# Two transformer layers: two attention kinds, each followed by mixture of experts

A Trainium2 kernel in Tile, and a series of changes to it. Each change is traced through the code, then its result is given.

The kernel runs 256 tokens through two layers: an attention with three distance patterns, then one with compressed, selected and window branches, each followed by 16 routed experts. The large weight blocks arrive over `nc.sync` in the order of the list `stream`; `take()` hands out the next block and prefetches up to `st["ahead"]` further ones, limited by `st["cap"]`. Large tiles share tag `"u"` with 16 slots, while split weights and the experts' down weights share tag `"hl"` with four; PSUM banks are dealt out by `B`. `moe_round` gathers up to 64 tokens per expert with one-hot matmuls, runs the experts and scatters the result back into `r`; if an expert has more than 64 tokens, three overflow rounds run inside `tc.If`. Tile orders all engines by the tiles that they read and write, and returns a slot when the tile's last reader or writer has finished.

## The inputs

The reference program's inputs, by name, type and shape:

~~~text
x: float32 [1, 256, 1024]
a_w_in: float32 [1, 1024, 9216]
a_w_out: float32 [1, 1024, 1024]
b_w_kv: float32 [1024, 1536]
b_cmp_pos: float32 [2, 32, 64]
b_cmp_w1: float32 [2, 2048, 256]
b_cmp_b1: float32 [2, 256]
b_cmp_w2: float32 [2, 256, 64]
b_cmp_b2: float32 [2, 64]
b_w_q: float32 [1, 1024, 1072]
b_b_q: float32 [1, 1072]
b_w_out: float32 [1, 1024, 1024]
moe_w_router: float32 [2, 1024, 20]
moe_b_router: float32 [2, 20]
moe_w_gate_up: float32 [2, 16, 1024, 512]
moe_w_down: float32 [2, 16, 256, 1024]
ln_mix_g: float32 [2, 1024]
ln_mix_b: float32 [2, 1024]
ln_ffn_g: float32 [2, 1024]
ln_ffn_b: float32 [2, 1024]
~~~

## The kernel

This version passes the check below.

~~~python
import numpy as np
import concourse.bass as bass
import concourse.tile as tile
from concourse import mybir
from contextlib import ExitStack
F32 = mybir.dt.float32
F32R = mybir.dt.float32r
BF16 = mybir.dt.bfloat16
I32 = mybir.dt.int32
U32 = mybir.dt.uint32
CX = 2
AH1, AH2, AH3, AH4 = 7, 12, 4, 8
PL = 0
AF = mybir.ActivationFunctionType
ALU = mybir.AluOpType
AX = mybir.AxisListType
PSUM = bass.MemoryType.PSUM
P = 128
T = 256
D = 1024
NH = 16
HD = 64
NE = 16
CAP = 64
ALPHA = float((2.0 * 2) ** 0.25)
EPS = 1e-5
NEG = -1e30
TINY = 1e-30
SLOPE = [float(np.float32(2.0 ** (-8.0 * (h + 1) / 16))) for h in range(NH)]
PERM = np.array([4 * k + a for a in range(4) for k in range(64)])
def _pack(parts):
    off, cols, n = {}, [], 0
    for k, v in parts.items():
        v = np.asarray(v, np.float32)
        off[k] = (n, n + v.shape[1])
        n += v.shape[1]
        cols.append(v)
    return np.ascontiguousarray(np.concatenate(cols, 1)), off
def _constants():
    pr = np.arange(P)
    t = PERM
    c = {}
    c["ident"] = np.eye(P)
    c["tri"] = np.triu(np.ones((P, P)), 1)
    qs = np.zeros((P, 8))
    for pp in range(8):
        qs[:64, pp] = 0.125 / SLOPE[2 * pp]
        qs[64:, pp] = 0.125 / SLOPE[2 * pp + 1]
    c["qs"] = qs
    c["iota"] = np.broadcast_to(np.arange(1, CAP + 1), (P, CAP))
    c["wdesc"] = np.broadcast_to(np.arange(4, 0, -1), (P, 4))
    c["io16"] = np.broadcast_to(np.arange(16), (P, 16))
    c["hmask"] = pr[:, None] // 32 == np.arange(4)[None, :]
    rv = np.zeros((P, 2))
    bc = np.full((P, 2, 16), NEG)
    for tc in range(2):
        dd = (tc * P + pr)[:, None] - (np.arange(16) * 16 + 31)[None, :]
        bc[:, tc] = np.where((dd >= 0) & (np.arange(16)[None, :] < 15), -dd, NEG)
        rv[:, tc] = (tc * P + pr) >= 31
    c["rowv"] = rv
    c["bcmp"] = bc.reshape(P, 32)
    sel = np.zeros((P, 20))
    for k in range(4):
        for e in range(20):
            sel[32 * k + e, e] = 1
    c["lsel"] = sel
    ad = np.full((P, 2, 512), NEG)
    for qc in range(2):
        tq = t[qc * P : (qc + 1) * P][:, None]
        d0 = tq - t[None, :]
        ad[:, qc, 0:256] = np.where((d0 >= 0) & (d0 <= 128), -d0, NEG)
        d1 = tq - t[qc * P : (qc + 1) * P][None, :]
        ad[:, qc, 256:384] = np.where((d1 >= 0) & (d1 % 4 == 0), -d1, NEG)
        ad[:, qc, 384:512] = np.where((d1 >= 0) & (d1 % 16 == 0), -d1, NEG)
    d0 = pr[:, None] - pr[None, :]
    near = np.where(d0 >= 0, -d0, NEG)
    far = -(d0 + 128)
    return _pack(c), ad.reshape(P, 1024).astype(np.float32), np.concatenate([near, far, near], 1).astype(np.float32)
(CONST, COFF), ADIST, BDIST = _constants()
NCONST = CONST.shape[1]
NU = 16
NB = 32 + 256 + 256 + 384 + 64 + 1 + 9 + 384
def trunk(tc, A, out, stop=None, dbg=None):
    nc = tc.nc
    V = nc.vector
    S = nc.scalar
    with ExitStack() as ctx:
        cpool = ctx.enter_context(tc.tile_pool(name="cpool", bufs=1))
        up = ctx.enter_context(tc.tile_pool(name="up", bufs=NU))
        hlp = ctx.enter_context(tc.tile_pool(name="hlp", bufs=4))
        pp = ctx.enter_context(tc.tile_pool(name="pp", bufs=4))
        ptp = ctx.enter_context(tc.tile_pool(name="ptp", bufs=5))
        kp = ctx.enter_context(tc.tile_pool(name="kp", bufs=5))
        sm = ctx.enter_context(tc.tile_pool(name="sm", bufs=3))
        mp = ctx.enter_context(tc.tile_pool(name="mp", bufs=2))
        def U(shape, name, dt=F32):
            return up.tile(shape, dt, tag="u", name=name)
        def HL(shape, name, dt=F32R):
            return hlp.tile(shape, dt, tag="hl", name=name)
        psum = {t: ctx.enter_context(tc.tile_pool(name="ps" + t, bufs=n, space=PSUM)) for t, n in (("A", 2), ("Y", 1), ("R", 1), ("S", 2), ("T", 1), ("O", 1))}
        rot, turn = {}, {}
        def banks(**uses):
            for k, v in uses.items():
                rot[k] = v
                turn[k] = 0
        def B(use, shape, name):
            tag = rot[use][turn[use] % len(rot[use])]
            turn[use] += 1
            return psum[tag].tile(shape, F32, tag=tag, name=name)
        def cst(key):
            a, b = COFF[key]
            return cs[:, a:b]
        def mm(out, l, r, start, stop):
            nc.tensor.matmul(out, l, r, start=start, stop=stop)
        def mm3(out, lH, lL, rH, rL, first, last):
            mm(out, lH, rH, first, False)
            mm(out, lH, rL, False, False)
            mm(out, lL, rH, False, last)
        def splitT(dstH, dstL, src):
            S.copy(dstH, src)
            V.tensor_tensor(dstL, src, dstH.bitcast(F32), op=ALU.subtract)
        stream = []
        for i in range(4):
            for b in range(9):
                stream.append((A["a_win"][i, b], "u"))
        for i in range(4):
            stream.append((A["a_wout"][i], "u"))
        def experts(layer):
            for p in range(8):
                for e in (2 * p, 2 * p + 1):
                    stream.append((A["gu"][layer, e, 0], "u"))
                    stream.append((A["gu"][layer, e, 1], "u"))
                    stream.append((A["dn"][layer, e], "hl"))
        experts(0)
        for b in (0, 1):
            stream.append((A["wkv"][b], "u"))
        for b in range(2):
            for hf in range(2):
                stream.append((A["w1"][b, hf], "u"))
        for b in (2, 3, 4, 5):
            stream.append((A["wkv"][b], "u"))
        for g in range(4):
            stream.append((A["wq"][g], "u"))
        for i in range(4):
            stream.append((A["b_wout"][i], "u"))
        experts(1)
        st = {"next": 0, "loaded": [], "ahead": 5, "cap": 10**9}
        def load_to(n):
            while len(st["loaded"]) < min(n, len(stream)):
                src, kind = stream[len(st["loaded"])]
                pieces = 4 if len(st["loaded"]) == 0 else 1
                t = U([P, 2048], "w") if kind == "u" else HL([P, 2048], "wd", F32)
                for q in range(pieces):
                    s = slice(q * 2048 // pieces, (q + 1) * 2048 // pieces)
                    nc.sync.dma_start(t[:, s], src[:, s])
                st["loaded"].append(t)
        def take():
            i = st["next"]
            st["next"] += 1
            load_to(min(i + 1 + st["ahead"], max(i + 1, st["cap"])))
            t = st["loaded"][i]
            st["loaded"][i] = None
            return t
        def split(w, pieces=1, pool=0):
            h = HL([P, 2048], "wh")
            l = HL([P, 2048], "wl")
            for q in range(pieces):
                s = slice(q * 2048 // pieces, (q + 1) * 2048 // pieces)
                S.copy(h[:, s], w[:, s])
                if pool:
                    a = slice(0, 2048 - pool)
                    b = slice(2048 - pool, 2048)
                    nc.gpsimd.tensor_tensor(l[:, b], w[:, b], h[:, b].bitcast(F32), op=ALU.subtract)
                    V.tensor_tensor(l[:, a], w[:, a], h[:, a].bitcast(F32), op=ALU.subtract)
                else:
                    V.tensor_tensor(l[:, s], w[:, s], h[:, s].bitcast(F32), op=ALU.subtract)
            return h, l
        cs = cpool.tile([P, NCONST], F32, name="cs")
        x = U([P, 2, D], "x")
        S.dma_start(cs[:, 0:P], A["cst"][:, 0:P])
        nc.sync.dma_start(x[:, 0], A["x"][0])
        nc.sync.dma_start(x[:, 1], A["x"][1])
        load_to(1)
        S.dma_start(cs[:, P:], A["cst"][:, P:])
        ident = cst("ident")
        adist_t = U([P, 1024], "adist")
        load_to(3)
        S.dma_start(adist_t, A["adist"])
        banks(A="AAYR", S="S", T="T", O="O")
        aH = U([P, 8, T], "xTH", F32R)
        aL = U([P, 8, T], "xTL", F32R)
        for c in range(2):
            for g in range(2):
                ps = B("A", [P, 4, P], "xps")
                for k in range(4):
                    kc = 4 * g + k
                    nc.tensor.transpose(ps[:, k], x[:, c, kc * P : (kc + 1) * P], ident)
                splitT(aH[:, 4 * g : 4 * g + 4, c * P : (c + 1) * P], aL[:, 4 * g : 4 * g + 4, c * P : (c + 1) * P], ps)
        def projT(w, aH, aL):
            ps = B("A", [P, 2, T], "psT_")
            wh, wl = [t.rearrange("p (k c) -> p k c", k=8) for t in w]
            for j in range(2):
                s = slice(j * P, (j + 1) * P)
                for k in range(8):
                    mm3(ps[:, j], wh[:, k, s], wl[:, k, s], aH[:, k], aL[:, k], k == 0, k == 7)
            return ps
        def projN(w, aH, aL):
            ps = B("A", [P, 2, T], "psN_")
            wh, wl = [t.rearrange("p (k c) -> p k c", k=8) for t in w]
            for j in range(2):
                s = slice(j * P, (j + 1) * P)
                for k in range(8):
                    mm3(ps[:, j], aH[:, k, s], aL[:, k, s], wh[:, k], wl[:, k], k == 0, k == 7)
            return ps
        def a_proj(i):
            q = U([P, 3, 2, T], "q")
            k = U([P, 3, 2, T], "k")
            v = U([P, 3, 2, T], "v")
            for g in range(3):
                for s in range(3):
                    w = split(take(), pieces=4 if i == g == s == 0 else 1)
                    if s == 0:
                        ps = projT(w, aH, aL)
                        for j in range(2):
                            S.activation(q[:, g, j], ps[:, j], AF.Copy, scale=cst("qs")[:, 2 * i + j : 2 * i + j + 1])
                    elif s == 1:
                        ps = projT(w, aH, aL)
                        V.tensor_copy(k[:, g], ps)
                    else:
                        ps = projN(w, aH, aL)
                        S.copy(v[:, g], ps)
            return q, k, v
        adist = adist_t.rearrange("p (c n) -> p c n", c=2)
        def a_attn(i, qkv, oH, oL, qc):
            q, k, v = qkv
            qs = slice(qc * P, (qc + 1) * P)
            po = B("O", [P, 2, P], "po")
            for pr in range(2):
                p = pp.tile([P, 2, 512], F32, tag="p", name="p")
                sc = [B("S", [P, 512], "sc") for hh in range(2)]
                for g, (c0, c1, ks) in enumerate(((0, 256, slice(0, 256)), (256, 384, qs), (384, 512, qs))):
                    for hh in range(2):
                        r = slice(64 * hh, 64 * hh + 64)
                        mm(sc[hh][:, c0:c1], q[r, g, pr, qs], k[r, g, pr, ks], True, True)
                for hh in range(2):
                    h = 4 * i + 2 * pr + hh
                    nm = sm.tile([P, 1], F32, tag="nm", name="nm")
                    l = sm.tile([P, 1], F32, tag="l", name="l")
                    V.tensor_tensor_reduce(out=p[:, hh], in0=sc[hh], in1=adist[:, qc], scale=-SLOPE[h], scalar=3e38, op0=ALU.add, op1=ALU.min, accum_out=nm)
                    S.activation(p[:, hh], p[:, hh], AF.Exp, bias=nm, scale=-1.0, accum_out=l)
                    V.reciprocal(l, l)
                    V.tensor_scalar(p[:, hh], p[:, hh], l, None, op0=ALU.mult)
                for hh in range(2):
                    pt = B("T", [P, 4, P], "pt")
                    for b in range(4):
                        nc.tensor.transpose(pt[:, b], p[:, hh, b * P : (b + 1) * P], ident)
                    pT = ptp.tile([P, 4, P], F32, tag="pT", name="pT")
                    if hh == 0:
                        S.copy(pT, pt)
                    else:
                        V.tensor_copy(pT, pt)
                    cols = slice(128 * pr + 64 * hh, 128 * pr + 64 * hh + 64)
                    for b, (g, kc) in enumerate(((0, 0), (0, 1), (1, qc), (2, qc))):
                        mm(po[64 * hh : 64 * hh + 64, pr], v[:, g, kc, cols], pT[:, b], b == 0, b == 3)
            splitT(oH[:, 2 * i : 2 * i + 2, qs], oL[:, 2 * i : 2 * i + 2, qs], po)
        def dump(ap):
            nc.sync.dma_start(dbg, ap)
        class OutProj:
            def __init__(self, tags):
                self.bank = [[B(t, [P, 512], "mix") for n in range(2)] for t in tags]
                self.w = {}
            def part(self, i, cs, keep=False):
                wh, wl = self.w.pop(i) if i in self.w else split(take())
                if keep:
                    self.w[i] = (wh, wl)
                for c in cs:
                    s = slice(c * P, (c + 1) * P)
                    for k2 in range(2):
                        k = 2 * i + k2
                        for n in range(2):
                            o = k2 * D + n * 512
                            mm3(self.bank[c][n], oH[:, k, s], oL[:, k, s], wh[:, o : o + 512], wl[:, o : o + 512], k == 0, k == 7)
            def add(self, c, h):
                for n in range(2):
                    s = slice(n * 512, (n + 1) * 512)
                    V.scalar_tensor_tensor(h[:, c, s], h[:, c, s], ALPHA, self.bank[c][n], op0=ALU.mult, op1=ALU.add)
        def load_ln(which, layer):
            t = U([P, 2, D], "lngb")
            nc.sync.dma_start(t[:, 0], A["ln_%s_g" % which][layer].partition_broadcast(P))
            nc.sync.dma_start(t[:, 1], A["ln_%s_b" % which][layer].partition_broadcast(P))
            return t
        def norm(r, h, gb):
            st = sm.tile([P, 2, 6], F32, tag="st", name="st")
            for n in range(2):
                V.bn_stats(st[:, n], r[:, n * 512 : (n + 1) * 512])
            mv = sm.tile([P, 2], F32, tag="mv", name="mv")
            V.bn_aggr(mv, st)
            ve = sm.tile([P, 1], F32, tag="ve", name="ve")
            yi = sm.tile([P, 1], I32, tag="yi", name="yi")
            y = sm.tile([P, 1], F32, tag="y", name="y")
            y2 = sm.tile([P, 1], F32, tag="y2", name="y2")
            V.tensor_scalar(ve, mv[:, 1:2], EPS, None, op0=ALU.add)
            V.tensor_scalar(yi, ve.bitcast(I32), -0.5, 1597463007.0, op0=ALU.mult, op1=ALU.add)
            y0 = yi.bitcast(F32)
            for n in range(3):
                V.tensor_mul(y2, ve, y0)
                V.tensor_scalar(y2, y2, y0, -0.5, op0=ALU.mult, op1=ALU.mult)
                V.scalar_tensor_tensor(y, y2, 1.5, y0, op0=ALU.add, op1=ALU.mult)
                y0 = y
            for n in range(2):
                s = slice(n * 512, (n + 1) * 512)
                V.scalar_tensor_tensor(h[:, s], r[:, s], mv[:, 0:1], gb[:, 0, s], op0=ALU.subtract, op1=ALU.mult)
                V.scalar_tensor_tensor(h[:, s], h[:, s], y, gb[:, 1, s], op0=ALU.mult, op1=ALU.add)
        tri = cpool.tile([P, P], BF16, name="tri")
        nc.gpsimd.tensor_copy(tri, cst("tri"))
        ones = cpool.tile([P, P], BF16, name="ones")
        nc.gpsimd.memset(ones, 1.0)
        iota = cst("iota")
        wrs = []
        for layer in range(2):
            wr = cpool.tile([P, 8, 32], F32, name="wr%d" % layer)
            nc.gpsimd.memset(wr, 0.0)
            S.dma_start(wr[:, :, 0:20], A["wr"][layer])
            wrs.append(wr)
        brs = cpool.tile([P, 2, 20], F32, name="brs")
        S.dma_start(brs, A["moe_b_router"].partition_broadcast(P))
        def transposeT(h, c, evac):
            for g in range(2):
                ps = B("S", [P, 4, P], "hps")
                for k in range(4):
                    kc = 4 * g + k
                    nc.tensor.transpose(ps[:, k], h[:, c, kc * P : (kc + 1) * P], ident)
                evac(g, ps)
        def route(layer, h, c, cc, sel):
            wr = wrs[layer]
            hT = pp.tile([P, 8, P], F32, tag="p", name="hT")
            transposeT(h, c, lambda g, ps: S.copy(hT[:, 4 * g : 4 * g + 4], ps))
            lt = B("T", [P, P], "lt")
            for k in range(8):
                b = 32 * (k % 4)
                mm(lt[b : b + 32], wr[:, k], hT[:, k], k < 4, k >= 4)
            ls = kp.tile([P, P], F32, tag="k", name="ls")
            V.tensor_copy(ls, lt)
            lg = B("O", [P, 20], "lg")
            mm(lg, ls, cst("lsel"), True, True)
            L = mp.tile([P, 20], F32, tag="L", name="L")
            V.tensor_add(L, lg, brs[:, layer])
            gm = sm.tile([P, 4], F32, tag="gm", name="gm")
            s4 = sm.tile([P, 4], F32, tag="s4", name="s4")
            V.tensor_reduce(gm[:, 0:1], L[:, 0:4], AX.X, ALU.max)
            V.scalar_tensor_tensor(s4, L[:, 0:4], gm[:, 0:1], cst("wdesc"), op0=ALU.is_equal, op1=ALU.mult)
            V.tensor_reduce(gm[:, 1:2], s4, AX.X, ALU.max)
            V.tensor_scalar(s4, s4, gm[:, 1:2], NEG, op0=ALU.not_equal, op1=ALU.mult)
            em = mp.tile([P, 16], F32, tag="em", name="em")
            V.tensor_tensor(em.rearrange("p (g e) -> p g e", g=4), L[:, 4:20].rearrange("p (g e) -> p g e", g=4), s4.unsqueeze(2).to_broadcast([P, 4, 4]), op=ALU.add)
            ev = sm.tile([P, 8], F32, tag="ev", name="ev")
            ei = sm.tile([P, 8], U32, tag="ei", name="ei")
            V.max(ev, em)
            V.max_index(ei, ev, em)
            o12 = mp.tile([P, 2, 16], F32, tag="o12", name="o12")
            V.tensor_tensor(o12, cst("io16").unsqueeze(1).to_broadcast([P, 2, 16]), ei[:, 0:2].unsqueeze(2).to_broadcast([P, 2, 16]), op=ALU.is_equal)
            V.tensor_add(sel[:, c], o12[:, 0], o12[:, 1])
            def weights():
                wt = sm.tile([P, 4], F32, tag="wt", name="wt")
                ex = sm.tile([P, 4], F32, tag="ex", name="ex")
                V.tensor_scalar(wt[:, 0:1], gm[:, 0:1], -1.0, None, op0=ALU.mult)
                S.activation(ex, L[:, 0:4], AF.Exp, bias=wt[:, 0:1], scale=1.0, accum_out=wt[:, 1:2])
                V.tensor_sub(wt[:, 2:3], ev[:, 1:2], ev[:, 0:1])
                S.activation(wt[:, 2:3], wt[:, 2:3], AF.Exp)
                V.scalar_tensor_tensor(wt[:, 1:2], wt[:, 2:3], 1.0, wt[:, 1:2], op0=ALU.add, op1=ALU.mult)
                V.reciprocal(wt[:, 1:2], wt[:, 1:2])
                V.tensor_mul(wt[:, 3:4], wt[:, 2:3], wt[:, 1:2])
                V.tensor_scalar(o12[:, 0], o12[:, 0], wt[:, 1:2], None, op0=ALU.mult)
                V.scalar_tensor_tensor(cc[:, c], o12[:, 1], wt[:, 3:4], o12[:, 0], op0=ALU.mult, op1=ALU.add)
            return weights
        def moe_round(layer, hH, hL, r, pos, cc, io, first, hook=None, weights=None, buf=None):
            for qd in range(4):
                es = slice(4 * qd, 4 * qd + 4)
                oh = ptp.tile([P, 2, 4, CAP], F32R, tag="pT", name="oh")
                for c in range(2):
                    V.tensor_tensor(oh[:, c], io.unsqueeze(1).to_broadcast([P, 4, CAP]), pos[:, c, es].unsqueeze(2).to_broadcast([P, 4, CAP]), op=ALU.is_equal)
                if qd == 0 and weights:
                    for w in weights:
                        w()
                xg = U([P, 8, 256], "xg") if first else buf["xg"]
                for k2 in range(4):
                    ps = B("A", [P, 2, 256], "gps")
                    for kk in range(2):
                        k = 2 * k2 + kk
                        n = 0
                        for hx in (hH, hL):
                            for c in range(2):
                                mm(ps[:, kk], hx[:, c, k * P : (k + 1) * P], oh[:, c].rearrange("p e s -> p (e s)"), n == 0, n == 3)
                                n += 1
                    if k2 % 2 == 0:
                        S.copy(xg[:, 2 * k2 : 2 * k2 + 2], ps)
                    else:
                        V.tensor_copy(xg[:, 2 * k2 : 2 * k2 + 2], ps)
                C = ptp.tile([P, 2, 4, CAP], F32, tag="pT", name="C")
                for c in range(2):
                    nc.gpsimd.tensor_tensor(C[:, c], oh[:, c].bitcast(F32), cc[:, c, es].unsqueeze(2).to_broadcast([P, 4, CAP]), op=ALU.mult)
                ohT = ptp.tile([P, 2, T], F32R, tag="pT", name="ohT")
                yH = U([P, 2, D], "yH", F32R) if first else buf["yH"]
                yL = U([P, 2, D], "yL", F32R) if first else buf["yL"]
                for j in range(2):
                    pair = 2 * qd + j
                    ct = B("T", [P, T], "ct")
                    Cf = C.rearrange("p c e s -> p c (e s)")
                    for c in range(2):
                        nc.tensor.transpose(ct[:, c * P : (c + 1) * P], Cf[:, c, j * P : (j + 1) * P], ident)
                    V.tensor_scalar(ohT[:, j], ct, 0.0, None, op0=ALU.not_equal)
                    junk = kp.tile([P, T], F32, tag="k", name="junk")
                    cslot = sm.tile([P, 1], F32, tag="cslot", name="cslot")
                    S.activation(junk, ct, AF.Copy, scale=0.5, accum_out=cslot)
                    wd = []
                    G = B("S", [P, 512], "G")
                    def gate_up(wg, ees):
                        for k in range(8):
                            for ee, w in zip(ees, wg):
                                mm(G[64 * ee : 64 * ee + 64], xg[:, k, j * P + 64 * ee : j * P + 64 * ee + 64], w[k // 4][:, (k % 4) * 512 : (k % 4 + 1) * 512], k == 0, k == 7)
                    if first:
                        wg = []
                        for ee in range(2):
                            wg.append([take(), take()])
                            wd.append(take())
                        gate_up(wg, (0, 1))
                    else:
                        for ee in range(2):
                            e = 2 * pair + ee
                            w = buf["w"]
                            wd.append(buf["wd"][ee])
                            for z, src in ((w[0], A["gu"][layer, e, 0]), (w[1], A["gu"][layer, e, 1]), (wd[ee], A["dn"][layer, e])):
                                nc.sync.dma_start(z, src)
                            gate_up([w], (ee,))
                    sil = kp.tile([P, 256], F32, tag="k", name="sil")
                    S.activation(sil, G[:, 0:256], AF.Tanh, scale=0.5)
                    V.scalar_tensor_tensor(sil, sil, 1.0, G[:, 0:256], op0=ALU.add, op1=ALU.mult)
                    hid = kp.tile([P, 256], F32, tag="k", name="hid")
                    V.scalar_tensor_tensor(hid, sil, cslot, G[:, 256:512], op0=ALU.mult, op1=ALU.mult)
                    ht = B("O", [P, 2, P], "ht")
                    for f in range(2):
                        nc.tensor.transpose(ht[:, f], hid[:, f * P : (f + 1) * P], ident)
                    hidT = kp.tile([P, 2, P], F32, tag="k", name="hidT")
                    S.copy(hidT, ht)
                    for n in range(2):
                        Y = B("A", [P, 512], "Y")
                        for f in range(2):
                            for ee in range(2):
                                s = slice(64 * ee, 64 * ee + 64)
                                o = f * D + n * 512
                                mm(Y[s], hidT[:, f, s], wd[ee][:, o : o + 512], f == 0, f == 1)
                        splitT(yH[:, j, n * 512 : (n + 1) * 512], yL[:, j, n * 512 : (n + 1) * 512], Y)
                if hook and qd == 2:
                    hook()
                for c in range(2):
                    for n in range(2):
                        s = slice(n * 512, (n + 1) * 512)
                        ps = B("A", [P, 512], "sps")
                        m = 0
                        for j in range(2):
                            for yy in (yH, yL):
                                mm(ps, ohT[:, j, c * P : (c + 1) * P], yy[:, j, s], m == 0, m == 3)
                                m += 1
                        f = ALPHA if (first and qd == 0) else 1.0
                        V.scalar_tensor_tensor(r[:, c, s], r[:, c, s], f, ps, op0=ALU.mult, op1=ALU.add)
        def moe(layer, r, prep, hook, tail):
            hH = U([P, 2, D], "hH", F32R)
            hL = U([P, 2, D], "hL", F32R)
            cc = mp.tile([P, 2, NE], F32, tag="cc", name="cc")
            sel = mp.tile([P, 2, NE], BF16, tag="sel", name="sel")
            weights = []
            for c in range(2):
                prep(c)
                weights.append(route(layer, r, c, cc, sel))
                for n in range(2):
                    s = slice(n * 512, (n + 1) * 512)
                    S.copy(hH[:, c, s], r[:, c, s])
            rk = B("O", [P, 3, NE], "rk")
            mm(rk[:, 0], tri, sel[:, 0], True, True)
            mm(rk[:, 1], ones, sel[:, 0], True, False)
            mm(rk[:, 1], tri, sel[:, 1], False, True)
            mm(rk[:, 2], ones, sel[:, 0], True, False)
            mm(rk[:, 2], ones, sel[:, 1], False, True)
            pos = mp.tile([P, 2, NE], F32, tag="pos", name="pos")
            V.scalar_tensor_tensor(pos, rk[:, 0:2], 1.0, sel, op0=ALU.add, op1=ALU.mult)
            cm = sm.tile([P, 1], F32, tag="cm", name="cm")
            cmi = sm.tile([P, 1], I32, tag="cmi", name="cmi")
            def late():
                for c in range(2):
                    for n in range(2):
                        s = slice(n * 512, (n + 1) * 512)
                        V.tensor_tensor(hL[:, c, s], r[:, c, s], hH[:, c, s].bitcast(F32), op=ALU.subtract)
                for w in weights:
                    w()
                V.tensor_reduce(cm, rk[:, 2], AX.X, ALU.max)
                V.tensor_copy(cmi, cm)
            moe_round(layer, hH, hL, r, pos, cc, iota, True, hook, [late])
            tail()
            mx = nc.values_load(cmi[0:1, 0:1], min_val=0, max_val=T)
            with tc.If(mx > CAP):
                buf = {"xg": U([P, 8, 256], "xg"), "yH": U([P, 2, D], "yH", F32R), "yL": U([P, 2, D], "yL", F32R), "w": [U([P, 2048], "w") for n in range(2)], "wd": [HL([P, 2048], "wd", F32) for n in range(2)]}
                for rnd in range(1, 4):
                    io = sm.tile([P, CAP], F32, tag="io", name="io")
                    V.tensor_scalar(io, iota, float(CAP * rnd), None, op0=ALU.add)
                    moe_round(layer, hH, hL, r, pos, cc, io, False, buf=buf)
                tail()
        oH = U([P, 8, T], "oTH", F32R)
        oL = U([P, 8, T], "oTL", F32R)
        cur = a_proj(0)
        for i in range(3):
            for qc in range(2):
                a_attn(i, cur, oH, oL, qc)
            cur = a_proj(i + 1)
        a_attn(3, cur, oH, oL, 0)
        gb = load_ln("mix", 0)
        op = OutProj("AA")
        st["ahead"] = AH1
        st["cap"] = 42
        for i in range(3):
            op.part(i, (0, 1))
        op.part(3, (0,), keep=True)
        st["cap"] = 40 + 48 + CX
        load_to(40 + AH2)
        op.add(0, x)
        a_attn(3, cur, oH, oL, 1)
        op.part(3, (1,))
        op.add(1, x)
        if stop == "mix":
            for c in range(2):
                norm(x[:, c], x[:, c], gb)
            dump(x)
            return
        st["ahead"] = AH2
        gbs = {}
        def prep(c, r=x, gb=gb):
            norm(r[:, c], r[:, c], gb)
        def tail0():
            if "h" not in gbs:
                gbs["h"] = (U([P, 2, D], "h1"), U([P, 8, T], "hTH", F32R), U([P, 8, T], "hTL", F32R))
            h, hTH, hTL = gbs["h"]
            for c in range(2):
                norm(x[:, c], h[:, c], gbs["ffn"])
                def evac(g, ps):
                    vH = hTH[:, 4 * g : 4 * g + 4].rearrange("p q (k a) -> p q a k", a=4)
                    vL = hTL[:, 4 * g : 4 * g + 4].rearrange("p q (k a) -> p q a k", a=4)
                    for a_ in range(2):
                        splitT(vH[:, :, 2 * c + a_], vL[:, :, 2 * c + a_], ps[:, :, 64 * a_ : 64 * a_ + 64])
                transposeT(h, c, evac)
        def hook0():
            gbs["ffn"] = load_ln("ffn", 0)
        moe(0, x, prep, hook0, tail0)
        h, hTH, hTL = gbs["h"]
        if stop == "moe":
            dump(h)
            return
        banks(A="A", S="SSY", T="TR", O="O")
        aH, aL = hTH, hTL
        st["cap"] = 10**9
        st["ahead"] = AH3
        bm = U([P, NB], "bm")
        S.dma_start(bm, A["bm"])
        o = [0]
        def piece(n):
            o[0] += n
            return bm[:, o[0] - n : o[0]]
        posT = piece(32).rearrange("p (b j) -> p b j", b=2)
        b1 = piece(256)
        w2 = piece(256).rearrange("p (b f d) -> p b f d", b=2, f=2)
        wgt = piece(384).rearrange("p (k n) -> p k n", k=8)
        b2v = piece(64)
        b2k = piece(1)
        bq = piece(9)
        bdist = piece(384)
        F = []
        for br in range(2):
            ps = projT(split(take(), pool=PL), aH, aL)
            Ft = U([P, 2, 520], "F")
            nc.gpsimd.memset(Ft[:, :, 512:520], 0.0)
            for g in range(4):
                for par in range(2):
                    src = ps[64 * (g % 2) : 64 * (g % 2) + 64, g // 2].rearrange("p (n j q) -> p q n j", j=8, q=2)[:, par]
                    rows = slice(64 * par, 64 * par + 64)
                    for ver in range(2):
                        V.tensor_tensor(
                            Ft[rows, ver, 128 * g : 128 * g + 128].rearrange("p (n j) -> p n j", j=8),
                            src,
                            posT[rows, br, 8 * ver : 8 * ver + 8].unsqueeze(1).to_broadcast([64, 16, 8]),
                            op=ALU.add,
                        )
            F.append(Ft)
        w1 = [[take() for hf in range(2)] for br in range(2)]
        hd = B("S", [P, 256], "hd")
        for jj in range(16):
            for br in range(2):
                mm(hd[64 * br : 64 * br + 64], F[br][:, jj // 8, jj : jj + 505 : 8], w1[br][jj // 8][:, (jj % 8) * 256 : (jj % 8 + 1) * 256], jj == 0, jj == 15)
        hs = kp.tile([P, 256], F32, tag="k", name="hs")
        V.tensor_add(hs, hd, b1)
        hz = kp.tile([P, 256], F32, tag="k", name="hz")
        V.tensor_mul(hz, hs, hs)
        V.tensor_scalar(hz, hz, 0.044715, 1.0, op0=ALU.mult, op1=ALU.add)
        V.tensor_mul(hz, hz, hs)
        S.activation(hz, hz, AF.Tanh, scale=float(np.sqrt(2 / np.pi)))
        V.scalar_tensor_tensor(hs, hz, 1.0, hs, op0=ALU.add, op1=ALU.mult)
        V.tensor_scalar(hs, hs, 0.5, None, op0=ALU.mult)
        hps = B("T", [P, 2, P], "hps2")
        for f in range(2):
            nc.tensor.transpose(hps[:, f], hs[:, f * P : (f + 1) * P], ident)
        hT = kp.tile([P, 2, P], F32, tag="k", name="chT")
        V.tensor_copy(hT, hps)
        hrep = U([P, 2, 4, 4, 32], "hrep")
        nc.gpsimd.memset(hrep, 0.0)
        for f in range(2):
            for j in range(4):
                nc.gpsimd.tensor_copy(hrep[:, f, :, j, 0:16], hT[:, f, 64:128].rearrange("p (g n) -> p g n", g=4))
        Kt = [U([P, 3, 528], "Kt", F32R) for n in range(3)]
        KH = [Kt[g // 3][:, g % 3] for g in range(4)]
        KL = [Kt[(4 + g) // 3][:, (4 + g) % 3] for g in range(4)]
        lo, hi = slice(0, 64), slice(64, 128)
        kc_ps = B("O", [64, 64], "kc_ps")
        for f in range(2):
            mm(kc_ps, w2[:, 0, f], hT[:, f, 0:64], f == 0, f == 1)
        kcs = sm.tile([64, 4, 16], F32, tag="kcs", name="kcs")
        V.tensor_scalar(kcs, kc_ps.rearrange("p (g n) -> p g n", g=4), b2k[0:64], None, op0=ALU.add)
        kcH = sm.tile([64, 4, 16], F32R, tag="kcH", name="kcH")
        S.copy(kcH, kcs)
        for g in range(4):
            for rows in (lo, hi):
                nc.gpsimd.tensor_copy(KH[g][rows, 256:272], kcH[:, g].bitcast(F32))
                nc.gpsimd.tensor_tensor(KL[g][rows, 256:272], kcs[:, g], kcH[:, g].bitcast(F32), op=ALU.subtract)
        VV = U([P, 2048], "VV")
        VB = VV[:, 0:1024].rearrange("p (b c n) -> p b c n", b=2, c=2)
        VC = VV[:, 1024:2048].rearrange("p (g j d) -> p g j d", g=4, j=4)
        hm = cst("hmask")
        for g in range(4):
            vc_ps = B("O", [P, 64], "vc_ps")
            for f in range(2):
                mm(vc_ps, hrep[:, f, g].rearrange("p j n -> p (j n)"), w2[:, 1, f], f == 0, f == 1)
            vcs = mp.tile([P, 64], F32, tag="vcs", name="vcs")
            V.tensor_add(vcs, vc_ps, b2v)
            nc.gpsimd.tensor_tensor(VC[:, g], vcs.unsqueeze(1).to_broadcast([P, 4, 64]), hm.unsqueeze(2).to_broadcast([P, 4, 64]), op=ALU.mult)
        for br in range(2):
            ps = projT(split(take(), pool=PL), aH, aL)
            for g in range(4):
                src = ps[64 * (g % 2) : 64 * (g % 2) + 64, g // 2].rearrange("p (c n) -> p c n", c=2)
                if br == 0:
                    dst = [K[g][:, 0:256].rearrange("p (c n) -> p c n", c=2) for K in (KH, KL)]
                    pieces = [(dst[0][:, 1], dst[1][:, 1], src[:, 0]), (dst[0][:, 0], dst[1][:, 0], src[:, 1])]
                else:
                    dst = [K[g][:, 272:528].rearrange("p (c n) -> p c n", c=2) for K in (KH, KL)]
                    pieces = [(dst[0], dst[1], src)]
                for dH, dL, s_ in pieces:
                    S.copy(dH[lo], s_)
                    S.copy(dH[hi], s_)
                    V.tensor_tensor(dL[lo], s_, dH[lo].bitcast(F32), op=ALU.subtract)
                    V.tensor_tensor(dL[hi], s_, dH[hi].bitcast(F32), op=ALU.subtract)
            ps = projN(split(take(), pool=PL), aH, aL)
            S.copy(VB[:, br], ps)
        wgH = HL([P, 8, P], "wgH")
        wgL = HL([P, 8, P], "wgL")
        zsrc = bm[:, 0:640].rearrange("p (a b) -> p a b", a=8)
        nc.gpsimd.tensor_scalar(wgH[:, :, 48:128], zsrc, 0.0, None, op0=ALU.mult)
        nc.gpsimd.tensor_scalar(wgL[:, :, 48:128], zsrc, 0.0, None, op0=ALU.mult)
        S.copy(wgH[:, :, 0:48], wgt)
        V.tensor_tensor(wgL[:, :, 0:48], wgt, wgH[:, :, 0:48].bitcast(F32), op=ALU.subtract)
        gp = B("A", [P, T], "gp")
        for k in range(8):
            mm3(gp, wgH[:, k], wgL[:, k], aH[:, k], aL[:, k], k == 0, k == 7)
        gT = kp.tile([64, T], F32, tag="k", name="gT")
        V.tensor_scalar(gT, gp[0:64], bq[0:64, 8:9], None, op0=ALU.add)
        gx = B("T", [P, 2, 64], "gx")
        for c in range(2):
            nc.tensor.transpose(gx[:, c], gT[:, c * P : (c + 1) * P], ident[0:64, 0:64])
        gates = mp.tile([P, 2, 3, 16], F32, tag="gates", name="gates", bufs=1)
        gf = gates.rearrange("p c b h -> p c (b h)")
        S.activation(gf, gx[:, :, 0:48], AF.Exp, scale=-1.0)
        V.tensor_scalar(gf, gf, 1.0, None, op0=ALU.add)
        V.reciprocal(gf, gf)
        rowv = cst("rowv")
        for c in range(2):
            V.tensor_scalar(gates[:, c, 0], gates[:, c, 0], rowv[:, c : c + 1], None, op0=ALU.mult)
        def b_q(g):
            ps = projT(split(take(), pool=PL), aH, aL)
            qS = U([P, 4, T], "qS", F32R)
            for pr in range(2):
                j = 2 * g + pr
                q = kp.tile([P, T], F32, tag="k", name="q")
                V.tensor_scalar(q, ps[:, pr], bq[:, j : j + 1], cst("qs")[:, j : j + 1], op0=ALU.add, op1=ALU.mult)
                S.copy(qS[lo, 2 * pr], q[lo])
                S.copy(qS[hi, 2 * pr + 1], q[hi])
                V.tensor_tensor(qS[hi, 2 * pr], q[lo], qS[lo, 2 * pr].bitcast(F32), op=ALU.subtract)
                V.tensor_tensor(qS[lo, 2 * pr + 1], q[hi], qS[hi, 2 * pr + 1].bitcast(F32), op=ALU.subtract)
            return qS
        bcmp = cst("bcmp").rearrange("p (c n) -> p c n", c=2)
        def b_attn(g, qS, oH, oL):
            for c in range(2):
                qs = slice(c * P, (c + 1) * P)
                nk = 128 * (c + 1)
                pc = mp.tile([P, 4, 32], F32, tag="pc", name="pc")
                nc.gpsimd.memset(pc, 0.0)
                ptiles = []
                for pr in range(2):
                    p = pp.tile([P, 2, 512], F32, tag="p", name="p")
                    ptiles.append(p)
                    nm = sm.tile([P, 3, 2], F32, tag="nmb", name="nmb")
                    l = sm.tile([P, 3, 2], F32, tag="lb", name="lb")
                    for hh in range(2):
                        hl = 2 * pr + hh
                        hg = 4 * g + hl
                        s0 = B("S", [P, 512], "s0")
                        if c == 0:
                            for n, K in enumerate((KH, KL)):
                                mm(s0[:, 0:272], qS[:, hl, qs], K[g][:, 128:400], n == 0, n == 1)
                            slc, cmp_, win = s0[:, 0:128], s0[:, 128:144], s0[:, 144:272]
                            bs, bw = bdist[:, 0:128], bdist[:, 0:128]
                        else:
                            s1 = B("S", [P, 512], "s1")
                            for n, K in enumerate((KH, KL)):
                                mm(s0[:, 0:272], qS[:, hl, qs], K[g][:, 0:272], n == 0, n == 1)
                            for n, K in enumerate((KH, KL)):
                                mm(s1[:, 0:256], qS[:, hl, qs], K[g][:, 272:528], n == 0, n == 1)
                            slc, cmp_, win = s0[:, 0:256], s0[:, 256:272], s1[:, 0:256]
                            bs, bw = bdist[:, 0:256], bdist[:, 128:384]
                        pq = p[:, hh]
                        for b, (dst, src, bias) in enumerate(((pc[:, hl, 0:16], cmp_, bcmp[:, c]), (pq[:, 0:nk], slc, bs), (pq[:, 256 : 256 + nk], win, bw))):
                            V.tensor_tensor_reduce(out=dst, in0=src, in1=bias, scale=-SLOPE[hg], scalar=3e38, op0=ALU.add, op1=ALU.min, accum_out=nm[:, b, hh : hh + 1])
                            S.activation(dst, dst, AF.Exp, bias=nm[:, b, hh : hh + 1], scale=-1.0, accum_out=l[:, b, hh : hh + 1])
                    V.tensor_scalar(l, l, TINY, None, op0=ALU.max)
                    V.reciprocal(l, l)
                    V.tensor_mul(l, l, gates[:, c, :, 4 * g + 2 * pr : 4 * g + 2 * pr + 2])
                    for hh in range(2):
                        hl = 2 * pr + hh
                        V.tensor_scalar(pc[:, hl, 0:16], pc[:, hl, 0:16], l[:, 0, hh : hh + 1], None, op0=ALU.mult)
                        V.tensor_scalar(p[:, hh, 0:nk], p[:, hh, 0:nk], l[:, 1, hh : hh + 1], None, op0=ALU.mult)
                        V.tensor_scalar(p[:, hh, 256 : 256 + nk], p[:, hh, 256 : 256 + nk], l[:, 2, hh : hh + 1], None, op0=ALU.mult)
                pct = B("T", [P, P], "pct")
                nc.tensor.transpose(pct, pc.rearrange("p j n -> p (j n)"), ident)
                pcT = mp.tile([P, P], F32, tag="pcT", name="pcT")
                S.copy(pcT, pct)
                po = B("O", [P, 2, P], "po")
                for pr in range(2):
                    for hh in range(2):
                        hl = 2 * pr + hh
                        pt = B("T", [P, 4, P], "ptb")
                        blocks = [(0, 0, 0), (1, 0, 256)] if c == 0 else [(0, 1, 0), (0, 0, 128), (1, 0, 256), (1, 1, 384)]
                        for b, (_, _, o_) in enumerate(blocks):
                            nc.tensor.transpose(pt[:, b], ptiles[pr][:, hh, o_ : o_ + P], ident)
                        pT = ptp.tile([P, 4, P], F32, tag="pT", name="pTb")
                        nb = len(blocks)
                        if hh == 0:
                            S.copy(pT[:, 0:nb], pt[:, 0:nb])
                        else:
                            V.tensor_copy(pT[:, 0:nb], pt[:, 0:nb])
                        po_ = po[64 * hh : 64 * hh + 64, pr]
                        for b, (br, kc, _) in enumerate(blocks):
                            mm(po_, VB[:, br, kc, 64 * g : 64 * g + 64], pT[:, b], b == 0, False)
                        mm(po_, VC[:, g, hl], pcT, False, True)
                for pr in range(2):
                    vH = oH[:, 2 * g + pr].rearrange("p (a k) -> p a k", a=4)[:, :, 32 * c : 32 * c + 32]
                    vL = oL[:, 2 * g + pr].rearrange("p (a k) -> p a k", a=4)[:, :, 32 * c : 32 * c + 32]
                    splitT(vH, vL, po[:, pr].rearrange("p (k a) -> p a k", a=4))
        oH = U([P, 8, T], "obTH", F32R)
        oL = U([P, 8, T], "obTL", F32R)
        cur = b_q(0)
        for g in range(4):
            b_attn(g, cur, oH, oL)
            if g < 3:
                cur = b_q(g + 1)
        st["ahead"] = AH4
        gb = load_ln("mix", 1)
        op = OutProj("AS")
        op.part(0, (0, 1))
        op.part(1, (0, 1))
        op.part(2, (0,), keep=True)
        op.part(3, (0,), keep=True)
        op.add(0, h)
        op.part(2, (1,))
        op.part(3, (1,))
        op.add(1, h)
        if stop == "mixb":
            for c in range(2):
                norm(h[:, c], h[:, c], gb)
            dump(h)
            return
        banks(A="AAYR", S="S", T="T", O="O")
        st["ahead"] = AH2
        def prep1(c, gb=gb):
            norm(h[:, c], h[:, c], gb)
        def tail1():
            if "h2" not in gbs:
                gbs["h2"] = U([P, 2, D], "h2")
            for c in range(2):
                norm(h[:, c], gbs["h2"][:, c], gbs["ffn"])
        def hook1():
            gbs["ffn"] = load_ln("ffn", 1)
        moe(1, h, prep1, hook1, tail1)
        for c in range(2):
            nc.sync.dma_start(out[c], gbs["h2"][:, c])
def layout(inp):
    f = lambda a: np.ascontiguousarray(np.asarray(a))
    o = {}
    x = np.asarray(inp["x"])[0]
    o["x"] = f(x[PERM].reshape(2, P, D))
    o["cst"] = CONST
    o["adist"] = ADIST
    w = np.asarray(inp["a_w_in"])[0].reshape(8, P, 9, 4, 256)
    o["a_win"] = f(w.transpose(3, 2, 1, 0, 4)).reshape(4, 9, P, 2048)
    def rows(w, n):
        return f(np.asarray(w).reshape(n, 2, P, D).transpose(0, 2, 1, 3)).reshape(n, P, 2048)
    o["a_wout"] = rows(np.asarray(inp["a_w_out"])[0], 4)
    o["b_wout"] = rows(np.asarray(inp["b_w_out"])[0], 4)
    o["wkv"] = f(np.asarray(inp["b_w_kv"]).reshape(8, P, 6, 256).transpose(2, 1, 0, 3)).reshape(6, P, 2048)
    wq = np.asarray(inp["b_w_q"])[0]
    o["wq"] = f(wq[:, :1024].reshape(8, P, 4, 256).transpose(2, 1, 0, 3)).reshape(4, P, 2048)
    o["w1"] = f(np.asarray(inp["b_cmp_w1"]).reshape(2, 2, 8, P, 256).transpose(0, 1, 3, 2, 4)).reshape(2, 2, P, 2048)
    bm = np.zeros((P, NB), np.asarray(inp["x"]).dtype)
    bq = np.asarray(inp["b_b_q"])[0]
    n = 0
    for a in (
        np.asarray(inp["b_cmp_pos"]).reshape(2, 16, P).transpose(2, 0, 1).reshape(P, 32),
        np.repeat(np.asarray(inp["b_cmp_b1"]), 64, axis=0),
        np.asarray(inp["b_cmp_w2"]).reshape(2, 2, P, 64).transpose(2, 0, 1, 3).reshape(P, 256),
        wq[:, 1024:].reshape(8, P, 48).transpose(1, 0, 2).reshape(P, 384),
        np.broadcast_to(np.asarray(inp["b_cmp_b2"])[1], (P, 64)),
        np.asarray(inp["b_cmp_b2"])[0].reshape(64, 1),
        bq[:1024].reshape(8, P).T,
        bq[1024:].reshape(48, 1),
        BDIST,
    ):
        bm[: a.shape[0], n : n + a.shape[1]] = a
        n += a.shape[1]
    o["bm"] = bm
    o["wr"] = f(np.asarray(inp["moe_w_router"]).reshape(2, 8, P, 20).transpose(0, 2, 1, 3))
    o["moe_b_router"] = f(inp["moe_b_router"])
    o["gu"] = f(np.asarray(inp["moe_w_gate_up"]).reshape(2, NE, 2, 4, P, 512).transpose(0, 1, 2, 4, 3, 5)).reshape(2, NE, 2, P, 2048)
    o["dn"] = f(np.asarray(inp["moe_w_down"]).reshape(2, NE, 2, P, D).transpose(0, 1, 3, 2, 4)).reshape(2, NE, P, 2048)
    for n in ("ln_mix_g", "ln_mix_b", "ln_ffn_g", "ln_ffn_b"):
        o[n] = f(inp[n])
    return o
def kernel(**inputs):
    import concourse.bacc as _bacc
    from concourse.bass_utils import run_bass_kernel_spmd as _run
    arrs = layout(inputs)
    nc = _bacc.Bacc("TRN2", target_bir_lowering=False, num_devices=1)
    aps, arrays = {}, {}
    for name, a in arrs.items():
        arrays["in_" + name] = a
        aps[name] = nc.dram_tensor("in_" + name, a.shape, mybir.dt.from_np(a.dtype), kind="ExternalInput").ap()
    out = nc.dram_tensor("out_0", (2, P, D), F32, kind="ExternalOutput").ap()
    with tile.TileContext(nc) as tc:
        trunk(tc, aps, out)
    r = _run(nc, [arrays], core_ids=[0])
    rows = r.results[0]["out_0"].reshape(T, D)
    res = np.empty((1, T, D), rows.dtype)
    res[0, PERM] = rows
    return res
~~~

## The check

Each version is built for the chip and then run in the instruction-level simulator with its race detector on. The run must end, and the outputs must be finite and agree with the reference within bounds. A version can fail by a data race (a PSUM bank conflict among them), a semaphore race, a deadlock, NaN or inf, wrong values, a read of memory that it has not written, or a refusal by the build. The simulator fills memory that was never written with NaN and refuses most reads of bytes that still belong to an earlier tile. Tile gives a tile its slot at its first write; tiles of one tag take their slots in the order in which the code first writes them, while other ready work may be reordered; a deadlock over slots is found when the kernel is built.

## Change 1, to the kernel above

~~~diff
--- before.py
+++ after.py
@@ -50,6 +50,7 @@
     c["iota"] = np.broadcast_to(np.arange(1, CAP + 1), (P, CAP))
     c["wdesc"] = np.broadcast_to(np.arange(4, 0, -1), (P, 4))
     c["io16"] = np.broadcast_to(np.arange(16), (P, 16))
+    c["eps"] = np.full((P, 1), EPS)
     c["hmask"] = pr[:, None] // 32 == np.arange(4)[None, :]
     rv = np.zeros((P, 2))
     bc = np.full((P, 2, 16), NEG)
@@ -295,18 +296,13 @@
                 V.bn_stats(st[:, n], r[:, n * 512 : (n + 1) * 512])
             mv = sm.tile([P, 2], F32, tag="mv", name="mv")
             V.bn_aggr(mv, st)
-            ve = sm.tile([P, 1], F32, tag="ve", name="ve")
-            yi = sm.tile([P, 1], I32, tag="yi", name="yi")
             y = sm.tile([P, 1], F32, tag="y", name="y")
             y2 = sm.tile([P, 1], F32, tag="y2", name="y2")
-            V.tensor_scalar(ve, mv[:, 1:2], EPS, None, op0=ALU.add)
-            V.tensor_scalar(yi, ve.bitcast(I32), -0.5, 1597463007.0, op0=ALU.mult, op1=ALU.add)
-            y0 = yi.bitcast(F32)
-            for n in range(3):
-                V.tensor_mul(y2, ve, y0)
-                V.tensor_scalar(y2, y2, y0, -0.5, op0=ALU.mult, op1=ALU.mult)
-                V.scalar_tensor_tensor(y, y2, 1.5, y0, op0=ALU.add, op1=ALU.mult)
-                y0 = y
+            S.activation(y, mv[:, 1:2], AF.Ln, bias=cst("eps"), scale=1.0)
+            S.activation(y, y, AF.Exp, scale=-0.5)
+            V.scalar_tensor_tensor(y2, mv[:, 1:2], EPS, y, op0=ALU.add, op1=ALU.mult)
+            V.tensor_scalar(y2, y2, y, -0.5, op0=ALU.mult, op1=ALU.mult)
+            V.scalar_tensor_tensor(y, y2, 1.5, y, op0=ALU.add, op1=ALU.mult)
             for n in range(2):
                 s = slice(n * 512, (n + 1) * 512)
                 V.scalar_tensor_tensor(h[:, s], r[:, s], mv[:, 0:1], gb[:, 0, s], op0=ALU.subtract, op1=ALU.mult)
~~~

In `norm`, the bit-trick seed and three refinement passes are replaced by `AF.Ln` and `AF.Exp` on the scalar engine plus one refinement pass, with `eps` added to the packed constants. Two things are to be checked: whether `y` after a single refinement of the table result is accurate enough for routing and output, and whether `cst("eps")` addresses a loaded column of `cs` with every other `COFF` slice still right.

`S.activation(y, mv[:, 1:2], AF.Ln, bias=cst("eps"), scale=1.0)` gives ln(var + eps), and `AF.Exp` with `scale=-0.5` turns it into a start value for 1/sqrt(var + eps). A variance is not negative, so the logarithm's argument is at least 1e-5. The three vector lines form y·(1.5 − 0.5·(var + eps)·y²), one Newton step, which takes a relative error e to about 1.5·e². The Trainium skill's page on activation LUTs puts exp at 187 ULP at worst over [-10, 10], about 2.2e-5; an error of 1e-4 in the logarithm adds 5e-5. Even e = 2e-4 leaves 6e-8, the size of one fp32 rounding.

`_pack` takes offsets and columns from one dict in one loop. `eps` follows `io16` at column 348; `hmask` becomes 349:353, and `rowv`, `bcmp` and `lsel` shift by one in `COFF` too. `NCONST` becomes 407 and sizes `cs`; `cs[:, P:]` is loaded from `A["cst"][:, P:]`, which includes the new column. `ident` stays at 0:128, and Tile orders that load before `AF.Ln`.

Verdict: it passes the check.

Result: the version passed the check.

## Change 2, to the kernel above

~~~diff
--- before.py
+++ after.py
@@ -519,7 +519,7 @@
         for i in range(3):
             op.part(i, (0, 1))
         op.part(3, (0,), keep=True)
-        st["cap"] = 40 + 48 + CX
+        st["cap"] = 40 + 48
         load_to(40 + AH2)
         op.add(0, x)
         a_attn(3, cur, oH, oL, 1)
@@ -595,13 +595,7 @@
                 mm(hd[64 * br : 64 * br + 64], F[br][:, jj // 8, jj : jj + 505 : 8], w1[br][jj // 8][:, (jj % 8) * 256 : (jj % 8 + 1) * 256], jj == 0, jj == 15)
         hs = kp.tile([P, 256], F32, tag="k", name="hs")
         V.tensor_add(hs, hd, b1)
-        hz = kp.tile([P, 256], F32, tag="k", name="hz")
-        V.tensor_mul(hz, hs, hs)
-        V.tensor_scalar(hz, hz, 0.044715, 1.0, op0=ALU.mult, op1=ALU.add)
-        V.tensor_mul(hz, hz, hs)
-        S.activation(hz, hz, AF.Tanh, scale=float(np.sqrt(2 / np.pi)))
-        V.scalar_tensor_tensor(hs, hz, 1.0, hs, op0=ALU.add, op1=ALU.mult)
-        V.tensor_scalar(hs, hs, 0.5, None, op0=ALU.mult)
+        S.activation(hs, hs, AF.Gelu_apprx_tanh)
         hps = B("T", [P, 2, P], "hps2")
         for f in range(2):
             nc.tensor.transpose(hps[:, f], hs[:, f * P : (f + 1) * P], ident)
~~~

The prefetch cap set before the first `moe` drops from 90 stream entries to 88, and the hand-written GELU on `hs` becomes one `AF.Gelu_apprx_tanh` activation. Two things are to be checked: whether `take()` still returns the two `wkv` blocks in stream order with a `"u"` slot available after the `tc.If`, and whether the activation on `hs` computes the same function as the removed `hz` chain.

Stream entries 0 to 39 belong to the first attention, 40 to 87 are the 48 expert blocks, and 88 and 89 are `wkv[0]` and `wkv[1]`. With the cap at 88, each expert `take()` calls `load_to` with at most 88, so no `wkv` tile holds a slot at the `tc.If`. Live there are `x`, `hH`, `hL`, the `ffn` `lngb`, `h1`, `hTH` and `hTL`, seven of 16; `buf` adds five. Afterwards the cap is `10**9` and `ahead` is 4. `take()` with `i` = 88 loads 88 to 92 and returns entry 88, the next call entry 89. With `h1`, `hTH`, `hTL` and `bm`, the five blocks make nine slots.

The removed lines form x + 0.044715·x³, take tanh of sqrt(2/pi) times it, and end with 0.5·x·(1 + tanh), GELU's tanh form. `AF.Gelu_apprx_tanh` is the table of that form, here without scale or bias. It rewrites `hs` element by element after `V.tensor_add` and before the transposes into `hps`, an order Tile takes from `hs`.

Verdict: it passes the check.

Result: the version passed the check.

## Change 3, to the kernel above

~~~diff
--- before.py
+++ after.py
@@ -427,8 +427,8 @@
                     else:
                         for ee in range(2):
                             e = 2 * pair + ee
-                            w = buf["w"]
-                            wd.append(buf["wd"][ee])
+                            w = [U([P, 2048], "w"), U([P, 2048], "w")]
+                            wd.append(HL([P, 2048], "wd", F32))
                             for z, src in ((w[0], A["gu"][layer, e, 0]), (w[1], A["gu"][layer, e, 1]), (wd[ee], A["dn"][layer, e])):
                                 nc.sync.dma_start(z, src)
                             gate_up([w], (ee,))
~~~

In the overflow rounds, each expert now takes fresh `w` and `wd` tiles from `U` and `HL` instead of reusing those in `buf`. Two things are to be checked: whether the tag `"u"` tiles live across the `tc.If` and the new `w` tiles fit in `NU` slots in first-write order, and whether each `wd` tile gets one of four `"hl"` slots and keeps it until its down matmuls finish.

In layer 0 the `tc.If` body uses seven outside tiles of tag `"u"`: `x`, `hH`, `hL`, the `ffn` `lngb`, `h1`, `hTH`, `hTL`. The cap of 90 makes `take()` also load entries 88 and 89, the first two `wkv` blocks, before the body's first write. Nine of 16 slots are held. The body's own tiles in this tag are `xg`, `yH`, `yL` and 3·4·2·2·2 = 96 `w` tiles. Those three and the `w` tiles are 99, enough to take every slot open to the body: 16 − 7 = 9.

The block is scheduled as one unit and starts only when as many slots are free as its body uses beyond those that its tiles already hold. It wants nine; seven are free. The `wkv` slots return after `split(take(), pool=PL)` below the `If`. That `split` first writes `wh` and `wl` of tag `"hl"`, which follow the body's `wd` tiles in that tag. The block waits for `split`, and `split` for the block.

The `wd` tiles alone would fit: two per `j` are live until the down matmuls, in four slots.

Verdict: it deadlocks.

Result: the version deadlocked.

~~~text
DeadlockException: Deadlock detected!
Tile pc_7447 (needed by I-7448, InstMemset from kernel.py::699) is waiting for a slot of tag 'pc' (without tag= or offset=, a tile's tag is its name) of pool 'mp' (bufs=2); all of that tag's slots are held by pc_7145, pc_7248.
Tile xg_4106 (needed by I-4105, BassTileConditionalBlock from kernel.py::500) is waiting for a slot of tag 'u' of pool 'up' (bufs=16); only 9 of that tag's slots are held (by h1_4004, hH_3065, hL_3066, hTH_4005, hTL_4006, lngb_3803, w_3888, w_3890, x_98), but this control-flow block can't start until as many are free as its body uses.
If the tiles on a line above must be live at the same time, raise bufs= for their tag or give some of them another tag.
  line 849, in kernel: with tile.TileContext(nc) as tc:
~~~

## Change 4, on top of change 1

~~~diff
--- before.py
+++ after.py
@@ -8,7 +8,6 @@
 BF16 = mybir.dt.bfloat16
 I32 = mybir.dt.int32
 U32 = mybir.dt.uint32
-CX = 2
 AH1, AH2, AH3, AH4 = 7, 12, 4, 8
 PL = 0
 AF = mybir.ActivationFunctionType
@@ -369,7 +368,7 @@
                 V.tensor_scalar(o12[:, 0], o12[:, 0], wt[:, 1:2], None, op0=ALU.mult)
                 V.scalar_tensor_tensor(cc[:, c], o12[:, 1], wt[:, 3:4], o12[:, 0], op0=ALU.mult, op1=ALU.add)
             return weights
-        def moe_round(layer, hH, hL, r, pos, cc, io, first, hook=None, weights=None, buf=None):
+        def moe_round(layer, hH, hL, r, pos, cc, io, first, hook=None, weights=None):
             for qd in range(4):
                 es = slice(4 * qd, 4 * qd + 4)
                 oh = ptp.tile([P, 2, 4, CAP], F32R, tag="pT", name="oh")
@@ -378,7 +377,7 @@
                 if qd == 0 and weights:
                     for w in weights:
                         w()
-                xg = U([P, 8, 256], "xg") if first else buf["xg"]
+                xg = U([P, 8, 256], "xg")
                 for k2 in range(4):
                     ps = B("A", [P, 2, 256], "gps")
                     for kk in range(2):
@@ -396,8 +395,8 @@
                 for c in range(2):
                     nc.gpsimd.tensor_tensor(C[:, c], oh[:, c].bitcast(F32), cc[:, c, es].unsqueeze(2).to_broadcast([P, 4, CAP]), op=ALU.mult)
                 ohT = ptp.tile([P, 2, T], F32R, tag="pT", name="ohT")
-                yH = U([P, 2, D], "yH", F32R) if first else buf["yH"]
-                yL = U([P, 2, D], "yL", F32R) if first else buf["yL"]
+                yH = U([P, 2, D], "yH", F32R)
+                yL = U([P, 2, D], "yL", F32R)
                 for j in range(2):
                     pair = 2 * qd + j
                     ct = B("T", [P, T], "ct")
@@ -407,7 +406,7 @@
                     V.tensor_scalar(ohT[:, j], ct, 0.0, None, op0=ALU.not_equal)
                     junk = kp.tile([P, T], F32, tag="k", name="junk")
                     cslot = sm.tile([P, 1], F32, tag="cslot", name="cslot")
-                    S.activation(junk, ct, AF.Copy, scale=0.5, accum_out=cslot)
+                    S.activation(junk, ct, AF.Copy, accum_out=cslot)
                     wd = []
                     G = B("S", [P, 512], "G")
                     def gate_up(wg, ees):
@@ -423,14 +422,13 @@
                     else:
                         for ee in range(2):
                             e = 2 * pair + ee
-                            w = buf["w"]
-                            wd.append(buf["wd"][ee])
+                            w = [U([P, 2048], "w"), U([P, 2048], "w")]
+                            wd.append(HL([P, 2048], "wd", F32))
                             for z, src in ((w[0], A["gu"][layer, e, 0]), (w[1], A["gu"][layer, e, 1]), (wd[ee], A["dn"][layer, e])):
                                 nc.sync.dma_start(z, src)
                             gate_up([w], (ee,))
                     sil = kp.tile([P, 256], F32, tag="k", name="sil")
-                    S.activation(sil, G[:, 0:256], AF.Tanh, scale=0.5)
-                    V.scalar_tensor_tensor(sil, sil, 1.0, G[:, 0:256], op0=ALU.add, op1=ALU.mult)
+                    S.activation(sil, G[:, 0:256], AF.Silu)
                     hid = kp.tile([P, 256], F32, tag="k", name="hid")
                     V.scalar_tensor_tensor(hid, sil, cslot, G[:, 256:512], op0=ALU.mult, op1=ALU.mult)
                     ht = B("O", [P, 2, P], "ht")
@@ -494,11 +492,10 @@
             tail()
             mx = nc.values_load(cmi[0:1, 0:1], min_val=0, max_val=T)
             with tc.If(mx > CAP):
-                buf = {"xg": U([P, 8, 256], "xg"), "yH": U([P, 2, D], "yH", F32R), "yL": U([P, 2, D], "yL", F32R), "w": [U([P, 2048], "w") for n in range(2)], "wd": [HL([P, 2048], "wd", F32) for n in range(2)]}
                 for rnd in range(1, 4):
                     io = sm.tile([P, CAP], F32, tag="io", name="io")
                     V.tensor_scalar(io, iota, float(CAP * rnd), None, op0=ALU.add)
-                    moe_round(layer, hH, hL, r, pos, cc, io, False, buf=buf)
+                    moe_round(layer, hH, hL, r, pos, cc, io, False)
                 tail()
         oH = U([P, 8, T], "oTH", F32R)
         oL = U([P, 8, T], "oTL", F32R)
@@ -515,7 +512,7 @@
         for i in range(3):
             op.part(i, (0, 1))
         op.part(3, (0,), keep=True)
-        st["cap"] = 40 + 48 + CX
+        st["cap"] = 40 + 48
         load_to(40 + AH2)
         op.add(0, x)
         a_attn(3, cur, oH, oL, 1)
@@ -591,13 +588,7 @@
                 mm(hd[64 * br : 64 * br + 64], F[br][:, jj // 8, jj : jj + 505 : 8], w1[br][jj // 8][:, (jj % 8) * 256 : (jj % 8 + 1) * 256], jj == 0, jj == 15)
         hs = kp.tile([P, 256], F32, tag="k", name="hs")
         V.tensor_add(hs, hd, b1)
-        hz = kp.tile([P, 256], F32, tag="k", name="hz")
-        V.tensor_mul(hz, hs, hs)
-        V.tensor_scalar(hz, hz, 0.044715, 1.0, op0=ALU.mult, op1=ALU.add)
-        V.tensor_mul(hz, hz, hs)
-        S.activation(hz, hz, AF.Tanh, scale=float(np.sqrt(2 / np.pi)))
-        V.scalar_tensor_tensor(hs, hz, 1.0, hs, op0=ALU.add, op1=ALU.mult)
-        V.tensor_scalar(hs, hs, 0.5, None, op0=ALU.mult)
+        S.activation(hs, hs, AF.Gelu_apprx_tanh)
         hps = B("T", [P, 2, P], "hps2")
         for f in range(2):
             nc.tensor.transpose(hps[:, f], hs[:, f * P : (f + 1) * P], ident)
~~~

The change drops `buf` so overflow rounds allocate their own tiles, uses `AF.Silu` and `AF.Gelu_apprx_tanh` for the hand-written forms, and lowers the prefetch cap set before the first `moe` to 88. Two things are to be checked: whether `AF.Silu` with the unscaled `cslot` reproduces the earlier `hid`, and whether the overflow rounds' `xg`, `yH`, `yL` and `w` tiles find `"u"` slots beside the tiles live across the `tc.If`.

With g in `G[:, 0:256]`, the removed pair gave (tanh(g/2) + 1)·g, which is 2·g·sigmoid(g), and `cslot` carried 0.5 times the sum of a row of `ct`. Their product is g·sigmoid(g) times the full row sum. `AF.Silu` yields g·sigmoid(g), and `AF.Copy` without a scale accumulates the full row sum. The factors 2 and 0.5 go together, in the first round and the overflow rounds alike, so `hid` keeps its scale.

At layer 0's `tc.If`, `x`, `hH`, `hL`, the `ffn` `lngb`, `h1`, `hTH` and `hTL` are live. The cap of 88 ends the prefetch at the last expert block, index 87, and `bm`, first written below the `If`, follows the body in tag order. Nine of 16 slots are free, which is every slot that the body's own seven outside tiles leave. One expert needs five: `xg`, `yH`, `yL` and a `w` pair, and each returns after `gate_up` or the scatter matmuls. In layer 1 five tiles are live, `h`, `hH`, `hL`, `lngb` and `h2`, with the stream used up, so 11 slots are free. In both layers tag `"hl"` is empty once the first round's down matmuls end, so the body's `wd` tiles have all four slots.

Verdict: it passes the check.

Result: the version passed the check.
